# A change to a kernel

A Trainium2 kernel in Tile for eight cores. Each change is traced through the code before it is run; then its result is given, and at the end why.

## The inputs

From the reference program:

~~~python
D_MODEL = 2048
BATCH = 1
SEQ = 256
DEPTH = 2
HEAD_DIM = 128
A_WIDTH = D_MODEL // 2
A_GROUPS = A_WIDTH // 128
CHUNK = 128
B_HEADS = (D_MODEL // 2) // HEAD_DIM
B_WIDTH = B_HEADS * HEAD_DIM
DILATED_PAIRS = ((128, 1), (512, 4), (2048, 16))
ATT_BLOCK = 128
C_HEADS = D_MODEL // HEAD_DIM
C_WIDTH = C_HEADS * HEAD_DIM
D_FF = 4 * D_MODEL
N_EVEN = (DEPTH + 1) // 2
N_ODD = DEPTH // 2
RMS_EPS = 1e-6
LN_EPS = 1e-5
kernel_name = "hybrid_gmlp_dilated_stickbreak_trunk"
_drawn_inputs = setup_float32
def setup_float32(seed: int = 0) -> dict:
    key = jax.random.key(0)
    ks = jax.random.split(key, 16)
    f32 = jnp.float32
    def nrm(k, shape, scale):
        return jax.random.normal(k, shape, f32) * scale
    def gain(k, shape):
        return 1.0 + 0.02 * jax.random.normal(k, shape, f32)
    return {
        "x": jax.random.normal(ks[0], (BATCH, SEQ, D_MODEL), f32),
        "norm_pre_mix": gain(ks[1], (DEPTH, D_MODEL)),
        "norm_post_mix": gain(ks[2], (DEPTH, D_MODEL)),
        "norm_pre_ffn": gain(ks[3], (DEPTH, D_MODEL)),
        "norm_post_ffn": gain(ks[4], (DEPTH, D_MODEL)),
        "ab_w_in": nrm(ks[5], (N_EVEN, D_MODEL, 2 * A_WIDTH + 3 * B_WIDTH), D_MODEL ** -0.5),
        "sgu_ln_g": gain(ks[6], (N_EVEN, A_WIDTH)),
        "sgu_ln_b": nrm(ks[7], (N_EVEN, A_WIDTH), 0.02),
        "sgu_w": nrm(ks[8], (N_EVEN, A_GROUPS, CHUNK, CHUNK), CHUNK ** -0.5),
        "sgu_b": 1.0 + nrm(ks[9], (N_EVEN, A_GROUPS, CHUNK), 0.1),
        "ab_w_out": nrm(ks[10], (N_EVEN, A_WIDTH + B_WIDTH, D_MODEL), (A_WIDTH + B_WIDTH) ** -0.5),
        "sb_w_in": nrm(ks[11], (N_ODD, D_MODEL, 3 * C_WIDTH), D_MODEL ** -0.5),
        "sb_w_out": nrm(ks[12], (N_ODD, C_WIDTH, D_MODEL), C_WIDTH ** -0.5),
        "ffn_w1": nrm(ks[13], (DEPTH, D_MODEL, D_FF), D_MODEL ** -0.5),
        "ffn_w2": nrm(ks[14], (DEPTH, D_FF, D_MODEL), D_FF ** -0.5),
    }
def setup_float32(seed=0):
    import zlib
    import numpy as np
    out = dict(_drawn_inputs(seed))
    spreads = {}
    factors = {'norm_post_mix': 2.941,
     'norm_pre_ffn': 3.245,
     'norm_post_ffn': 10.363,
     'sgu_ln_g': 6.931,
     'sgu_ln_b': 7.124}
    for name, (base, spread) in spreads.items():
        noise = np.random.default_rng([zlib.crc32(name.encode()), seed]).standard_normal(out[name].shape)
        drawn = base * np.exp(spread * noise) if base else spread * noise
        out[name] = __import__('jax').numpy.asarray(drawn.astype(out[name].dtype))
    for name, factor in factors.items():
        out[name] = (out[name] * factor).astype(out[name].dtype)
    return out
def setup_inputs():
    return {k: jnp.asarray(v).astype(jnp.bfloat16) for k, v in setup_float32(0).items()}
~~~

## The kernel

This version passes the check below.

~~~python
import ml_dtypes
import numpy as np
import concourse.bass as bass
import concourse.tile as tile
from concourse import mybir
F32 = mybir.dt.float32
BF16 = mybir.dt.bfloat16
ALU = mybir.AluOpType
ACT = mybir.ActivationFunctionType
AX = mybir.AxisListType
G8 = [list(range(8))]
NEG = -1.0e30
SC = 128.0 ** -0.5
EIGHT = ("core_a", "core_b", "hbm")
def input_shard_spec():
    return {
        "ffn_w1": (None, None, EIGHT),
        "ffn_w2": (None, EIGHT, None),
        "sb_w_out": (None, EIGHT, None),
    }
def _constants():
    p = np.arange(128)
    zsel = np.zeros((128, 240), np.float32)
    zsel[p, 112 + p % 16] = 1.0
    gmean = (p[:, None] % 16 == p[None, :] % 16).astype(np.float32) / 2048.0
    ident = np.eye(128, dtype=np.float32)
    d = p[:, None] + 128 - np.arange(256)[None, :]
    cnt = ((d >= 0) & (d <= 128)).astype(np.int64) + ((d >= 0) & (d % 4 == 0)) + ((d >= 0) & (d % 16 == 0))
    lnc = np.where(cnt > 0, np.log(np.maximum(cnt, 1)), NEG).astype(np.float32)
    dist = np.maximum(d, 0).astype(np.float32)
    negu = np.where(p[:, None] >= p[None, :], -1.0, 0.0).astype(np.float32)
    negone = -np.ones((128, 128), np.float32)
    mneg = np.where(p[:, None] >= p[None, :], NEG, 0.0).astype(np.float32)
    tril_t = (p[:, None] <= p[None, :]).astype(np.float32)
    selln = np.zeros((128, 4), np.float32)
    selln[np.arange(32), np.arange(32) % 4] = 1.0 / 1024.0
    slopes = np.exp2(-(np.arange(8, dtype=np.float32) + 1.0)).astype(np.float32)
    return {
        "gm": gmean,
        "l0": np.concatenate([selln, lnc], axis=1),
        "b0": np.concatenate([ident, tril_t, dist], axis=1).astype(ml_dtypes.bfloat16),
        "b1": np.concatenate([zsel, mneg], axis=1).astype(ml_dtypes.bfloat16),
        "l1": np.concatenate([negu, negone], axis=1),
        "slp": slopes.reshape(8, 1),
    }
def kernel(tc, ins, outs):
    nc = tc.nc
    out = outs[0]
    cst = {n: nc.inline_tensor(np.ascontiguousarray(v), f"c_{n}") for n, v in _constants().items()}
    from contextlib import ExitStack
    es = ExitStack()
    with es:
        P = es.enter_context(tc.sbuf_pool(name="persist", bufs=1))
        W = es.enter_context(tc.sbuf_pool(name="work", bufs=2))
        PA = es.enter_context(tc.psum_pool(name="pacc", bufs=3))
        PT = es.enter_context(tc.psum_pool(name="patt", bufs=2))
        PY = es.enter_context(tc.psum_pool(name="pys", bufs=1))
        PP = es.enter_context(tc.psum_pool(name="ptp", bufs=1))
        PS = es.enter_context(tc.psum_pool(name="psm", bufs=1))
        dep_info = mybir.DependencyInfo(mybir.DependencyClass.Sync, mybir.DependencyReason.DATA)
        chain = []
        def wdma(o, i, depth=4, gate=None):
            d = nc.sync.dma_start(out=o, in_=i)
            if gate is not None:
                tc.add_manual_dep(d.ins, gate.ins.name, dep_info, reason="gate")
            if len(chain) >= depth:
                tc.add_manual_dep(d.ins, chain[-depth].ins.name, dep_info, reason="throttle")
            chain.append(d)
        xb = [P.tile([128, 256], BF16, name=f"xb{h}") for h in range(2)]
        x32 = [P.tile([128, 256], F32, name=f"x32{h}") for h in range(2)]
        gmt = P.tile([128, 128], F32, name="gmt")
        idft = P.tile([128, 128], F32, name="idft")
        cl0 = P.tile([128, 260], F32, name="cl0")
        cb0 = P.tile([128, 512], BF16, name="cb0")
        cb1 = P.tile([128, 368], BF16, name="cb1")
        cl1 = P.tile([128, 256], F32, name="cl1")
        slp = P.tile([128, 1], F32, name="slp")
        gm, idf = gmt[:], idft[:]
        selln, lnc = cl0[0:32, 0:4], cl0[:, 4:260]
        idb, trilt, dist = cb0[:, 0:128], cb0[:, 128:256], cb0[:, 256:512]
        zsel, mneg = cb1[:, 0:240], cb1[:, 240:368]
        negu, negone = cl1[:, 0:128], cl1[:, 128:256]
        gains = {}
        for nm in ("norm_pre_mix", "norm_post_mix", "norm_pre_ffn", "norm_post_ffn"):
            for l in range(2):
                gains[nm, l] = P.tile([128, 256], BF16, name=f"g_{nm}{l}")
        hrecv = [[P.tile([128, 128, 16], BF16, name=f"hr{h}{k}") for k in range(2)] for h in range(2)]
        yrecv = [[P.tile([128, 2048], BF16, name=f"yr{h}{k}") for k in range(2)] for h in range(2)]
        frecv = [P.tile([128, 2048], BF16, name=f"fr{h}") for h in range(2)]
        rst = P.tile([32, 128], F32, name="rst")
        lnr = P.tile([1, 256], BF16, name="lnr")
        bs = P.tile([1, 128], BF16, name="bs")
        wsg = P.tile([128, 128], BF16, name="wsg")
        epsr = P.tile([128, 1], F32, name="epsr")
        ones1 = P.tile([1, 128], BF16, name="ones1")
        cc = es.enter_context(tc.collective(
            replica_groups=G8,
            shared_outs=[t[:] for h in range(2) for k in range(2) for t in (hrecv[h][k], yrecv[h][k])]
            + [frecv[0][:], frecv[1][:], rst[:]],
            sems=32))
        sems = list(cc.sems)
        E = mybir.EngineType
        es.enter_context(tc.manual_schedule(engines={E.PE, E.Activation, E.DVE, E.SP}))
        x = ins["x"]
        def load_gain(eng, nm, l):
            v = ins[nm][l].rearrange("(j c) -> j c", j=8).unsqueeze(1).to_broadcast([8, 16, 256])
            eng.dma_start(out=gains[nm, l][:], in_=v)
        pid = nc.sync.partition_id()
        nc.gpsimd.dma_start(out=cb0[:], in_=cst["b0"][:, :])
        load_gain(nc.scalar, "norm_pre_mix", 0)
        nc.scalar.dma_start(out=gmt[:], in_=cst["gm"][:, :])
        for h in range(2):
            nc.sync.dma_start(out=xb[h][:],
                              in_=x[0][bass.ds(pid * 16 + 128 * h, 16), :].rearrange("t (j c) -> j t c", j=8))
        wv0 = ins["ab_w_in"][0].rearrange("(kt p) (s n) -> p kt s n", p=128, s=5)
        win = {}
        wo_src0 = ins["ab_w_out"][0].rearrange("(s q) n -> q s n", s=2)
        wslot = [P.tile([128, 2, 16, 128], BF16, name=f"mix0_{i}", tag=f"mix{i}") for i in range(3)]
        def load_win(nm, s, qs=(0, 1), gate=None):
            if nm not in win:
                win[nm] = wslot[len(win) // 2][:, len(win) % 2]
            t = win[nm]
            for q in qs:
                wdma(t[:, 8 * q:8 * q + 8, :], wv0[:, 8 * q:8 * q + 8, s, bass.ds(pid * 128, 128)], 3, gate)
        load_win("va", 1)
        load_win("u", 0, (0,))
        wo0 = []
        def load_rest(gate):
            load_win("u", 0, (1,), gate)
            nc.sync.dma_start(out=cl0[:], in_=cst["l0"][:, :])
            nc.sync.dma_start(out=slp[:], in_=cst["slp"][bass.ds(pid, 1), :].to_broadcast([128, 1]))
            load_win("q", 2)
            nc.sync.dma_start(out=wsg[:], in_=ins["sgu_w"][0][bass.ds(pid, 1)].rearrange("o i j -> (o i) j"))
            nc.sync.dma_start(out=lnr[:, 0:128], in_=ins["sgu_ln_g"][0:1, bass.ds(pid * 128, 128)])
            nc.sync.dma_start(out=lnr[:, 128:256], in_=ins["sgu_ln_b"][0:1, bass.ds(pid * 128, 128)])
            nc.sync.dma_start(out=bs[:], in_=ins["sgu_b"][0][bass.ds(pid, 1), :])
            load_win("k", 3)
            load_win("vb", 4)
            for n in range(4):
                t = P.tile([128, 2, 512], BF16, name=f"wo{n}", tag=f"wo{n}")
                wdma(t[:], wo_src0[bass.ds(pid * 128, 128), :, 512 * n:512 * n + 512])
                wo0.append(t)
            nc.sync.dma_start(out=cb1[:], in_=cst["b1"][:, :])
            load_gain(nc.sync, "norm_post_mix", 0)
            load_gain(nc.sync, "norm_pre_ffn", 0)
        class Ffn:
            def __init__(self, l, pieces, depth):
                self.l, self.pieces, self.depth, self.i = l, pieces, depth, 0
                self.w1, self.w2, self.hid, self.part, self.last = [], [], {}, {}, {}
                self.s1 = ins["ffn_w1"][l].rearrange("(kt p) n -> p kt n", p=128)
                self.s2 = ins["ffn_w2"][l].rearrange("(kt p) n -> p kt n", p=128)
            def feed(self, n, gate=None):
                for _ in range(n):
                    c, q = divmod(self.i, self.pieces)
                    if c < 4:
                        if q == 0:
                            self.w1.append(P.tile([128, 16, 256], BF16, name=f"w1_{self.l}{c}", tag=f"w1_{c}"))
                        m = 16 // self.pieces
                        wdma(self.w1[c][:, m * q:m * q + m, :], self.s1[:, m * q:m * q + m, 256 * c:256 * c + 256],
                             self.depth, gate)
                    else:
                        c -= 4
                        if q == 0:
                            self.w2.append(P.tile([128, 8, 512], BF16, name=f"w2_{self.l}{c}", tag=f"w2_{c}"))
                        m = 8 // self.pieces
                        wdma(self.w2[c][:, m * q:m * q + m, :], self.s2[:, m * q:m * q + m, 512 * c:512 * c + 512],
                             self.depth, gate)
                    gate = None
                    self.i += 1
            def up(self, h, hsrc, c, hooks={}):
                if c == 0:
                    self.hid[h] = W.tile([128, 8, 128], BF16, name=f"hid{h}", bufs=1)
                hid = self.hid[h]
                ps = PA.tile([128, 512], F32, name="acc")
                for f in range(2):
                    for kt in range(16):
                        nc.tensor.matmul(ps[:, 128 * f:128 * f + 128], lhsT=self.w1[c][:, kt, 128 * f:128 * f + 128],
                                         rhs=hsrc[:, :, kt], start=(kt == 0), stop=(kt == 15))
                        hooks.get((2 * c + f, kt), lambda: None)()
                    if f == 1:
                        rl = W.tile([128, 256], F32, name="rl")
                        nc.scalar.activation(rl[:], ps[:, 0:256], ACT.Relu)
                        nc.vector.tensor_tensor(hid[:, 2 * c:2 * c + 2, :].rearrange("p a b -> p (a b)"),
                                                rl[:], rl[:], ALU.mult)
                    hooks.get(2 * c + f, lambda: None)()
            def down(self, h, **kw):
                return Reduce(h, [self.hid[h][:, i, :] for i in range(8)], self.w2, 1, **kw)
        def warm(n):
            ps = PA.tile([128, 512], F32, name="acc")
            for _ in range(n):
                nc.tensor.matmul(ps[:], lhsT=idb, rhs=cb0[:], start=True, stop=True)
        def rstd(ss, n):
            ps = PS.tile([128, n], F32, name="ps")
            nc.tensor.matmul(ps[:], lhsT=gm, rhs=ss, start=True, stop=True)
            r = W.tile([128, n], F32, name="rr")
            nc.scalar.activation(r[:], ps[:], ACT.Ln, bias=epsr[:])
            nc.scalar.activation(r[:], r[:], ACT.Exp, scale=-0.5)
            return r
        def sumsq(src, ss):
            junk = W.tile([128, 256], F32, name="junk")
            nc.scalar.activation(junk[:], src, ACT.Square, accum_out=ss)
        def scale_h(h, r, gain):
            hb = W.tile([128, 256], BF16, name="hb")
            nc.vector.scalar_tensor_tensor(hb[:], x32[h][:], r, gain[:], ALU.mult, ALU.mult)
            return hb
        def flip(hb):
            tp = PP.tile([128, 256], BF16, name="tp")
            for c in range(2):
                nc.tensor.transpose(tp[:, 128 * c:128 * c + 128], hb[:, 128 * c:128 * c + 128], idb)
            return tp
        def send_h(tp, dst):
            snd = W.tile([128, 256], BF16, name="snd")
            last = nc.vector.tensor_copy(snd[:].rearrange("p (t j a) -> p a j t", a=2, j=8),
                                  tp[:].rearrange("p (a j t) -> p a j t", a=2, j=8))
            sem = sems.pop(0)
            cc.remote_dma_broadcast_einops(
                dst[:].rearrange("p (r t) k -> p r (t k)", r=8), snd[:], remote_sem=sem, repeat="R p c -> S p R c")
            cc.wait_inc(sem, 16, acquire=[dst[:]])
            return last
        class Norm:
            def __init__(self, red, gpost, gpre=None, dst=None):
                self.h, self.recv, self.gpost, self.gpre, self.dst = red.h, red.recv, gpost, gpre, dst
                self.dve = red.dve
            def s1(self):
                h = self.h
                if self.dve:
                    y = self.recv[:].rearrange("p (r c) -> p r c", r=8)
                    t = W.tile([128, 4, 256], F32, name="ysum", bufs=1)
                    for n in (4, 2, 1):
                        src = y if n == 4 else t
                        nc.vector.tensor_tensor(t[:, 0:n, :], src[:, 0:n, :], src[:, n:2 * n, :], ALU.add)
                    ys = t[:, 0, :]
                else:
                    ys = PY.tile([128, 256], F32, name="ys")
                for j in range(0 if self.dve else 8):
                    nc.tensor.matmul(ys[:], lhsT=zsel[:, 112 - 16 * j:240 - 16 * j],
                                     rhs=self.recv[:, 256 * j:256 * j + 256], start=(j == 0), stop=(j == 7))
                self.ss = xss[h]
                self.yg = W.tile([128, 256], F32, name="yg")
                if self.gpre is None:
                    sumsq(ys[:], self.ss[:, 0:1])
                nc.vector.tensor_tensor(self.yg[:], ys[:], self.gpost[:], ALU.mult)
                if self.gpre is not None:
                    sumsq(ys[:], self.ss[:, 0:1])
                    jv = W.tile([128, 256], F32, name="jv")
                    nc.vector.scalar_tensor_tensor(jv[:], x32[h][:], 2.0, self.yg[:], ALU.mult, ALU.mult,
                                                   accum_out=self.ss[:, 2:3])
                    sumsq(self.yg[:], self.ss[:, 1:2])
            def s2(self):
                self.s2a()
                if self.gpre is not None:
                    self.s2b()
            def s2a(self, mid=lambda: None):
                h = self.h
                n = 1 if self.gpre is None else 4
                ps = PS.tile([128, n], F32, name="ps")
                nc.tensor.matmul(ps[:], lhsT=gm, rhs=self.ss[:, 0:n], start=True, stop=True)
                mid()
                r = W.tile([128, 1], F32, name="rr")
                nc.scalar.activation(r[:], ps[:, 0:1], ACT.Ln, bias=epsr[:])
                nc.scalar.activation(r[:], r[:], ACT.Exp, scale=-0.5)
                if n == 1:
                    xo = W.tile([128, 256], BF16, name="xo")
                    nc.vector.scalar_tensor_tensor(xo[:], self.yg[:], r[:], x32[h][:], ALU.mult, ALU.add)
                    self.fin(xo)
                    return
                m = W.tile([128, 4], F32, name="ms")
                nc.vector.tensor_copy(m[:], ps[:])
                na = W.tile([128, 1], F32, name="na")
                nc.vector.tensor_scalar_mul(na[:], m[:, 3:4], -1.0)
                self.ae = W.tile([128, 1], F32, name="ae")
                nc.vector.tensor_scalar_add(self.ae[:], m[:, 3:4], 1e-6)
                v = W.tile([128, 1], F32, name="mv")
                nc.vector.scalar_tensor_tensor(v[:], m[:, 1:2], r[:], m[:, 2:3], ALU.mult, ALU.add)
                nc.vector.scalar_tensor_tensor(v[:], v[:], r[:], na[:], ALU.mult, ALU.max)
                nc.vector.scalar_tensor_tensor(x32[h][:], self.yg[:], r[:], x32[h][:], ALU.mult, ALU.add)
                self.r, self.v = r, v
            def s2b(self):
                h, r, v = self.h, self.r, self.v
                r2 = W.tile([128, 1], F32, name="r2")
                nc.scalar.activation(r2[:], v[:], ACT.Ln, bias=self.ae[:])
                nc.scalar.activation(r2[:], r2[:], ACT.Exp, scale=-0.5)
                self.hb = scale_h(h, r2[:], self.gpre)
            def s4(self):
                self.s4t()
                self.s4c()
                self.s5()
            def s4t(self):
                self.tp = flip(self.hb)
            def s4c(self):
                self.sent = send_h(self.tp, self.dst)
            def s5(self):
                xss[self.h] = W.tile([128, 4], F32, name=f"ss{self.h}")
                sumsq(x32[self.h][:], xss[self.h][:, 3:4])
            def fin(self, xo):
                h = self.h
                np_ = 1 + h
                w = 2048 // np_
                for i in range(np_):
                    sem = sems.pop(0)
                    dst = frecv[h][:, w * i:w * i + w]
                    cc.remote_dma_broadcast_einops(dst, xo[128 // np_ * i:128 // np_ * (i + 1), :], remote_sem=sem,
                                                   repeat="R (j t) c -> S (R t) (j c)", sizes={"t": 16})
                    cc.wait_inc(sem, 16, acquire=[dst])
                    eng = nc.scalar if i else nc.sync
                    eng.dma_start(out=out[0][128 * h:128 * h + 128, w * i:w * i + w], in_=dst)
        class Reduce:
            def __init__(self, h, lhs, wchunks, k, widths=(512, 512, 512, 512), pieces=(2, 2), evac="avav", hooks={},
                         defer=(), dve=False):
                self.dve = dve
                self.recv, self.sends, self.evacs, self.h, self.k = yrecv[h][k], [], [], h, k
                self.part = W.tile([128, 2048], BF16, name=f"part{h}", bufs=1)
                nk = len(lhs)
                ends = [sum(pieces[:i + 1]) for i in range(len(pieces))]
                col = done = 0
                for idx, w in enumerate(widths):
                    n, off = divmod(col, 512)
                    ps = PA.tile([128, 512], F32, name="acc")
                    for i in range(nk):
                        nc.tensor.matmul(ps[:, 0:w], lhsT=lhs[i], rhs=wchunks[n][:, i, off:off + w],
                                         start=(i == 0), stop=(i == nk - 1))
                        hooks.get((8 + n, i), lambda: None)()
                    o = self.part[:, col:col + w]
                    self.evacs.append((nc.scalar.copy if evac[idx] == "a" else nc.vector.tensor_copy)(o, ps[:, 0:w]))
                    col += w
                    if idx + 1 in ends:
                        self.sends.append((done, col))
                        if len(self.sends) - 1 not in defer:
                            self.send(len(self.sends) - 1)
                        done = col
                    if off + w == 512:
                        hooks.get(8 + n, lambda: None)()
            def send(self, i):
                a, b = self.sends[i]
                sem = sems.pop(0)
                if self.dve:
                    dst = self.recv[a // 16:b // 16, :].rearrange("p (r c) -> p r c", r=8)
                    cc.remote_dma_broadcast_einops(dst, self.part[:, a:b], remote_sem=sem,
                                                   rearrange="R (S t) (j c) -> S (j t) R c", sizes={"t": 16, "c": 256})
                else:
                    dst = self.recv[:, a:b]
                    cc.remote_dma_broadcast_einops(dst, self.part[:, a:b], remote_sem=sem,
                                                   rearrange="R (S t) c -> S (R t) c")
                cc.wait_inc(sem, 16, acquire=[dst])
        nc.vector.memset(epsr[:], 1e-6)
        nc.vector.memset(ones1[:], 1.0)
        xss = [W.tile([128, 4], F32, name=f"ss{h}") for h in range(2)]
        nc.vector.tensor_copy(idf, idb)
        nc.scalar.preload_act_table_set("natural_log_exp_and_others")
        warm(2)
        r0 = []
        for h in range(2):
            if h == 0:
                sumsq(xb[h][:], xss[h][:, 3:4])
            else:
                jv = W.tile([128, 256], F32, name="jv")
                nc.vector.scalar_tensor_tensor(jv[:], xb[h][:], 1.0, xb[h][:], ALU.mult, ALU.mult,
                                               accum_out=xss[h][:, 3:4])
            r0.append(rstd(xss[h][:, 3:4], 1))
        hs = [hrecv[0][0], hrecv[1][0]]
        for h in range(2):
            hb = W.tile([128, 256], BF16, name="hb")
            nc.vector.scalar_tensor_tensor(hb[:], xb[h][:], r0[h][:], gains["norm_pre_mix", 0][:], ALU.mult, ALU.mult)
            gate = send_h(flip(hb), hs[h])
            warm(1 + 5 * h)
        for h in range(2):
            nc.vector.tensor_copy(x32[h][:], xb[h][:])
        load_rest(gate)
        def block(w, tok, ps=None, qs=(0, 1), split=True):
            if ps is None:
                ps = PA.tile([128, 512], F32, name="acc")
            order = [(q, h) for q in range(2) for h in range(2)] if split else [(q, h) for h in range(2) for q in range(2)]
            for i, (q, h) in enumerate(order):
                if q not in qs:
                    continue
                for kt in range(8 * q, 8 * q + 8):
                    a, b = hs[h][:, :, kt], w[:, kt, :]
                    nc.tensor.matmul(ps[:, 128 * h:128 * h + 128], lhsT=a if tok else b, rhs=b if tok else a,
                                     start=(i == 0 and kt == 0), stop=(kt == 15), skip_group_check=True)
            return ps
        ps = block(win["va"], True, split=False)
        vg = P.tile([128, 2, 128], F32, name="vg")
        st = P.tile([128, 4], F32, name="st")
        for h in range(2):
            nc.scalar.activation(vg[:, h, :], ps[:, 128 * h:128 * h + 128], ACT.Gelu, accum_out=st[:, 2 * h:2 * h + 1])
            jk = W.tile([128, 128], F32, name="jk")
            nc.scalar.activation(jk[:], vg[:, h, :], ACT.Square, accum_out=st[:, 2 * h + 1:2 * h + 2])
        psu = block(win["u"], False, qs=(0,))
        pst = PS.tile([4, 128], F32, name="ps")
        nc.tensor.matmul(pst[:], lhsT=st[:], rhs=idf, start=True, stop=True)
        stT = P.tile([4, 128], F32, name="stT")
        nc.vector.tensor_copy(stT[:], pst[:])
        sem = sems.pop(0)
        cc.remote_dma_broadcast_einops(rst[:], stT[:], remote_sem=sem, repeat="R p c -> S (R p) c")
        cc.wait_inc(sem, 16, acquire=[rst[:]])
        block(win["u"], False, psu, qs=(1,))
        ug = P.tile([128, 256], F32, name="ug")
        nc.scalar.activation(ug[:], psu[:, 0:256], ACT.Gelu)
        nc.scalar.preload_act_table_set("natural_log_exp_and_others")
        bias = P.tile([128, 256], F32, name="bias")
        nslp = P.tile([128, 1], F32, name="nslp")
        nc.vector.tensor_scalar_mul(nslp[:], slp[:], -1.0)
        nc.vector.scalar_tensor_tensor(bias[:], dist, nslp[:], lnc, ALU.mult, ALU.add)
        ps = block(win["q"], False)
        qT = P.tile([128, 256], BF16, name="qT")
        nc.vector.tensor_copy(qT[:], ps[:, 0:256])
        wt = P.tile([128, 128], BF16, name="wt")
        tpw = PP.tile([128, 256], BF16, name="tp")
        nc.tensor.transpose(tpw[:, 0:128], wsg[:], idb)
        nc.vector.tensor_tensor(wt[:], tpw[:, 0:128], trilt, ALU.mult)
        lnw = PY.tile([128, 256], F32, name="ys")
        nc.tensor.matmul(lnw[:], lhsT=ones1[:], rhs=lnr[:], start=True, stop=True)
        psl = PS.tile([128, 4], F32, name="ps")
        nc.tensor.matmul(psl[:], lhsT=rst[:], rhs=selln, start=True, stop=True)
        lst = P.tile([128, 2, 2], F32, name="lst")
        nc.vector.tensor_copy(lst[:].rearrange("p a b -> p (a b)"), psl[:])
        var = P.tile([128, 2], F32, name="var")
        nc.vector.tensor_tensor(var[:], lst[:, :, 0], lst[:, :, 0], ALU.mult)
        nc.vector.tensor_tensor(var[:], lst[:, :, 1], var[:], ALU.subtract)
        nc.vector.tensor_scalar(var[:], var[:], 0.0, 1e-5, ALU.max, ALU.add)
        nc.scalar.activation(var[:], var[:], ACT.Ln)
        nc.scalar.activation(var[:], var[:], ACT.Exp, scale=-0.5)
        vn = P.tile([128, 2, 128], F32, name="vn")
        vb16 = P.tile([128, 2, 128], BF16, name="vb16")
        for h in range(2):
            nc.vector.scalar_tensor_tensor(vn[:, h, :], vg[:, h, :], lst[:, h, 0:1], lnw[:, 0:128], ALU.subtract, ALU.mult)
            nc.vector.scalar_tensor_tensor(vb16[:, h, :], vn[:, h, :], var[:, h:h + 1], lnw[:, 128:256], ALU.mult, ALU.add)
        ps = block(win["k"], False)
        kT = P.tile([128, 256], BF16, name="kT")
        nc.vector.tensor_copy(kT[:], ps[:, 0:256])
        mix = PA.tile([128, 512], F32, name="acc")
        aT = P.tile([128, 256], BF16, name="aT")
        for h in range(2):
            o = mix[:, 128 * h:128 * h + 128]
            nc.tensor.matmul(o, lhsT=vb16[:, h, :], rhs=wt[:], start=True, stop=False)
            nc.tensor.matmul(o, lhsT=ones1[:], rhs=bs[:], start=False, stop=True)
        sps = []
        for h in range(2):
            nk = 128 * (h + 1)
            sp = PT.tile([128, 512], F32, name="att")
            nc.tensor.matmul(sp[:, 0:nk], lhsT=qT[:, 128 * h:128 * h + 128], rhs=kT[:, 0:nk], start=True, stop=True)
            sps.append(sp)
        psv = [PA.tile([128, 512], F32, name="acc") for _ in range(2)]
        def vb_part(h, qs):
            for kt in [8 * q + i for q in qs for i in range(8)]:
                nc.tensor.matmul(psv[h][:, 0:128], lhsT=hs[h][:, :, kt], rhs=win["vb"][:, kt, :],
                                 start=(kt == 0), stop=(kt == 15))
        vb_part(0, (0,))
        vb_part(1, (0,))
        vb_part(0, (1,))
        vv = P.tile([128, 256], BF16, name="vv")
        oT = P.tile([128, 256], BF16, name="oT")
        class Soft:
            def __init__(self, h):
                self.h, self.nk = h, 128 * (h + 1)
            def max_(self):
                h, nk = self.h, self.nk
                s = W.tile([128, 256], F32, name="s")
                nc.vector.scalar_tensor_tensor(s[:, 0:nk], sps[h][:, 0:nk], SC, bias[:, 256 - nk:256], ALU.mult, ALU.add)
                nm = W.tile([128, 1], F32, name="nm")
                nc.vector.tensor_reduce(nm[:], s[:, 0:nk], AX.X, ALU.max, negate=True)
                self.s, self.nm = s, nm
            def exp_(self):
                nk, s, nm = self.nk, self.s, self.nm
                self.den = W.tile([128, 1], F32, name="den")
                self.e = W.tile([128, 256], F32, name="e")
                nc.scalar.activation(self.e[:, 0:nk], s[:, 0:nk], ACT.Exp, bias=nm[:], accum_out=self.den[:])
            def div_(self):
                nk = self.nk
                rd = W.tile([128, 1], F32, name="rd")
                nc.vector.reciprocal(rd[:], self.den[:])
                self.pb = pb = W.tile([128, 256], BF16, name="pb")
                nc.vector.tensor_scalar_mul(pb[:, 0:nk], self.e[:, 0:nk], rd[:])
            def tp_(self):
                pb = self.pb
                self.tp = PP.tile([128, 256], BF16, name="tp")
                for b in range(self.h + 1):
                    nc.tensor.transpose(self.tp[:, 128 * b:128 * b + 128], pb[:, 128 * b:128 * b + 128], idb)
            def pt_(self, copy):
                nk = self.nk
                self.pt = W.tile([128, 256], BF16, name="pt")
                copy(self.pt[:, 0:nk], self.tp[:, 0:nk])
            def pv_(self, copy):
                h, pt = self.h, self.pt
                po = PT.tile([128, 512], F32, name="att")
                for b in range(h + 1):
                    nc.tensor.matmul(po[:, 0:128], lhsT=vv[:, 128 * b:128 * b + 128], rhs=pt[:, 128 * b:128 * b + 128],
                                     start=(b == 0), stop=(b == h))
                copy(oT[:, 128 * h:128 * h + 128], po[:, 0:128])
        def mid(red, l, kind):
            h = red.h
            if kind == "mix":
                return Norm(red, gains["norm_post_mix", l], gains["norm_pre_ffn", l], hrecv[h][1])
            return Norm(red, gains["norm_post_ffn", l], gains["norm_pre_mix", l + 1], hrecv[h][0])
        HALF = (512, 512, 512, 256, 256)
        fA, fB = Soft(0), Soft(1)
        fA.max_()
        fA.exp_()
        nc.vector.tensor_tensor(aT[:], mix[:, 0:256], ug[:], ALU.mult)
        fA.div_()
        fA.tp_()
        nc.scalar.copy(vv[:, 0:128], psv[0][:, 0:128])
        fA.pt_(nc.vector.tensor_copy)
        vb_part(1, (1,))
        fA.pv_(nc.scalar.copy)
        nc.scalar.copy(vv[:, 128:256], psv[1][:, 0:128])
        fB.max_()
        ffn0 = Ffn(0, 4, 4)
        ffn0.feed(1)
        lhs = [[aT[:, 128 * h:128 * h + 128], oT[:, 128 * h:128 * h + 128]] for h in range(2)]
        yA = Reduce(0, lhs[0], wo0, 0, HALF, (1, 1, 1, 2), "avava", {8: fB.exp_})
        ffn0.feed(8, yA.evacs[2])
        fB.div_()
        nA = mid(yA, 0, "mix")
        nA.s1()
        fB.tp_()
        fB.pt_(nc.scalar.copy)
        nA.s2a(lambda: fB.pv_(nc.vector.tensor_copy))
        nA.s2b()
        yB = Reduce(1, lhs[1], wo0, 0, (512,) * 4, (4,), "aaaa", {10: nA.s4t}, (0,))
        nB = mid(yB, 0, "mix")
        nA.s4c()
        yB.send(0)
        ffn0.feed(7, yB.evacs[-1])
        nA.s5()
        warm(9)
        qkv = []
        def load_late():
            for nm, l in (("norm_post_ffn", 0), ("norm_pre_mix", 1), ("norm_post_mix", 1), ("norm_pre_ffn", 1),
                          ("norm_post_ffn", 1)):
                load_gain(nc.sync, nm, l)
            nc.sync.dma_start(out=cl1[:], in_=cst["l1"][:, :])
            sbw = ins["sb_w_in"][0].rearrange("(kt p) (s n) -> p kt s n", p=128, s=3)
            for s in range(3):
                t = P.tile([128, 16, 256], BF16, name=f"qkv{s}", tag=f"mix{s}")
                for q in range(4):
                    wdma(t[:, 4 * q:4 * q + 4, :], sbw[:, 4 * q:4 * q + 4, s, bass.ds(pid * 256, 256)], 3)
                qkv.append(t)
        hk = {(1, 8): nB.s1, (2, 15): nB.s2, (5, 3): nB.s4}
        for c in range(4):
            ffn0.up(0, nA.dst, c, hk)
        ffn0.feed(16, nB.sent)
        load_late()
        for c in range(3):
            ffn0.up(1, nB.dst, c)
        yA = ffn0.down(0)
        wo1 = []
        sbo = ins["sb_w_out"][0].rearrange("(s p) n -> p s n", p=128)
        for n in range(4):
            t = P.tile([128, 2, 512], BF16, name=f"wo1{n}", tag=f"wo{n}")
            wdma(t[:], sbo[:, :, 512 * n:512 * n + 512], 3)
            wo1.append(t)
        nA = mid(yA, 0, "ffn")
        hk = {(8, 0): nA.s1, (8, 6): nA.s2, 9: nA.s4}
        ffn0.up(1, nB.dst, 3, hk)
        yB = ffn0.down(1, widths=HALF, pieces=(2, 1, 2), evac="avava", hooks=hk)
        ffn1 = Ffn(1, 4, 3)
        ffn1.feed(9)
        nB = mid(yB, 0, "ffn")
        q1, k1, v1 = {}, {}, {}
        def col_half(h, s, hd, ps):
            for kt in range(16):
                nc.tensor.matmul(ps[:, 128 * hd:128 * hd + 128], lhsT=qkv[s][:, kt, 128 * hd:128 * hd + 128],
                                 rhs=hrecv[h][0][:, :, kt], start=(kt == 0), stop=(kt == 15))
        def qk_half(h, mid_hook=None):
            ps = PA.tile([128, 512], F32, name="acc")
            for hd in range(2):
                col_half(h, 0, hd, ps)
            q1[h] = P.tile([128, 256], BF16, name=f"q1{h}")
            nc.vector.tensor_scalar_mul(q1[h][:], ps[:, 0:256], SC)
            ps = PA.tile([128, 512], F32, name="acc")
            col_half(h, 1, 0, ps)
            if mid_hook:
                mid_hook()
            col_half(h, 1, 1, ps)
            k1[h] = P.tile([128, 256], BF16, name=f"k1{h}")
            nc.scalar.copy(k1[h][:], ps[:, 0:256])
        def v_part(h, kts, ps=None):
            if ps is None:
                ps = PA.tile([128, 512], F32, name="acc")
            for kt in kts:
                nc.tensor.matmul(ps[:, 0:256], lhsT=hrecv[h][0][:, :, kt], rhs=qkv[2][:, kt, :],
                                 start=(kt == 0), stop=(kt == 15))
            return ps
        def v_copy(h, ps):
            v1[h] = P.tile([128, 256], BF16, name=f"v1{h}")
            nc.vector.tensor_copy(v1[h][:], ps[:, 0:256])
        class Stick:
            def __init__(self, h):
                self.h = h
                self.blocks = [h] if h == 0 else [1, 0]
            def z_(self):
                h = self.h
                self.z, self.sp, self.w = {}, {}, {}
                for b in self.blocks:
                    z = self.z[b] = PT.tile([128, 512], F32, name="att")
                    for hd in range(2):
                        o = z[:, 128 * hd:128 * hd + 128]
                        nc.tensor.matmul(o, lhsT=k1[b][:, 128 * hd:128 * hd + 128],
                                         rhs=q1[h][:, 128 * hd:128 * hd + 128],
                                         start=(hd == 0), stop=(b != h), skip_group_check=True)
                        if b == h:
                            nc.tensor.matmul(o, lhsT=idb, rhs=mneg, start=False, stop=True, skip_group_check=True)
                self.e = {}
                for b in self.blocks:
                    a = W.tile([128, 256], F32, name=f"sa{b}", bufs=1)
                    nc.scalar.activation(a[:], self.z[b][:, 0:256], ACT.Abs)
                    self.e[b] = a
            def e_(self):
                e = self.e
                for b in self.blocks:
                    nc.scalar.activation(e[b][:], e[b][:], ACT.Exp, scale=-1.0)
            def ln_(self):
                e = self.e
                for b in self.blocks:
                    nc.scalar.activation(e[b][:], e[b][:], ACT.Ln, bias=1.0)
            def sp_(self, blocks=None):
                e = self.e
                for b in blocks or self.blocks:
                    self.sp[b] = W.tile([128, 256], F32, name=f"ssp{b}", bufs=1)
                    nc.vector.scalar_tensor_tensor(self.sp[b][:], self.z[b][:, 0:256], 0.0, e[b][:], ALU.max, ALU.add)
            def u_(self):
                h = self.h
                for b in self.blocks:
                    o = self.z[b][:, 0:256]
                    if b != h:
                        nc.tensor.matmul(o, lhsT=negone, rhs=self.sp[h][:], start=False, stop=False,
                                         skip_group_check=True)
                    nc.tensor.matmul(o, lhsT=negu, rhs=self.sp[b][:], start=False, stop=True, skip_group_check=True)
                    self.w[b] = W.tile([128, 256], BF16, name=f"sw{b}", bufs=1)
                    nc.scalar.activation(self.w[b][:], o, ACT.Exp)
            def pv_(self):
                h = self.h
                po = PA.tile([128, 512], F32, name="acc")
                nb = len(self.blocks)
                for i, b in enumerate(self.blocks):
                    for hd in range(2):
                        nc.tensor.matmul(po[:, 128 * hd:128 * hd + 128], lhsT=v1[b][:, 128 * hd:128 * hd + 128],
                                         rhs=self.w[b][:, 128 * hd:128 * hd + 128],
                                         start=(i == 0 and hd == 0), stop=(i == nb - 1), skip_group_check=True)
                o1 = P.tile([128, 256], BF16, name=f"o1{h}")
                nc.scalar.copy(o1[:], po[:, 0:256])
                self.o = [o1[:, 0:128], o1[:, 128:256]]
        def warm_y(n):
            ps = PY.tile([128, 256], F32, name="ys")
            for _ in range(n):
                nc.tensor.matmul(ps[:], lhsT=idb, rhs=cb0[:, 0:256], start=True, stop=True)
        sA, sB = Stick(0), Stick(1)
        qk_half(0, nB.s1)
        ps = v_part(0, range(6))
        sA.z_()
        nB.s2a()
        sA.e_()
        sA.ln_()
        v_part(0, range(6, 16), ps)
        sA.sp_()
        nB.s2b()
        v_copy(0, ps)
        warm_y(2)
        sA.u_()
        warm_y(2)
        nB.s4t()
        nB.s4c()
        ffn1.feed(1, nB.sent)
        warm_y(2)
        sA.pv_()
        warm_y(3)
        yA = Reduce(0, sA.o, wo1, 0, HALF, (2, 1, 2), "avava")
        nB.s5()
        ffn1.feed(7, yA.evacs[-1])
        nA = mid(yA, 1, "mix")
        qk_half(1, nA.s1)
        ps = v_part(1, range(3))
        nA.s2a()
        sB.z_()
        v_part(1, range(3, 8), ps)
        nA.s2b()
        sB.e_()
        v_part(1, range(8, 16), ps)
        nA.s4t()
        sB.ln_()
        nA.s4c()
        ffn1.feed(6, nA.sent)
        sB.sp_([1, 0])
        v_copy(1, ps)
        warm_y(6)
        sB.u_()
        ffn1.up(0, nA.dst, 0, {0: sB.pv_})
        nA.s5()
        yB = Reduce(1, sB.o, wo1, 0, dve=True)
        ffn1.feed(9, yB.evacs[-1])
        nB = mid(yB, 1, "mix")
        hk = {4: nB.s1, 7: nB.s2a, (8, 3): nB.s2b, (9, 0): nB.s4}
        for c in range(1, 4):
            ffn1.up(0, nA.dst, c, hk)
        yA = ffn1.down(0, pieces=(4,), hooks=hk, dve=True)
        nA = Norm(yA, gains["norm_post_ffn", 1])
        hk = {2: nA.s1, 5: nA.s2}
        for c in range(4):
            ffn1.up(1, nB.dst, c, hk)
        yB = ffn1.down(1, widths=(512, 512, 512, 384, 128), pieces=(2, 1, 1, 1), evac="avava")
        nB = Norm(yB, gains["norm_post_ffn", 1])
        nB.s1()
        nB.s2()
~~~

## The check

Each version is built for the chip and then run in the instruction-level simulator with its race detector on. The run must end, and the outputs must be finite and agree with the reference within bounds. A version can fail by a data race, a semaphore race, a deadlock, NaN or inf, wrong values, a read of memory that it has not written, or a refusal by the build. The simulator fills memory that was never written with NaN and refuses most reads of bytes that still belong to an earlier tile. Tile gives a tile its slot at its first write; tiles of one tag take their slots in the order in which the code first writes them, while other ready work may be reordered; a deadlock over slots is found when the kernel is built.

## Change 1, to the kernel above

~~~diff
--- before.py
+++ after.py
@@ -97,7 +97,7 @@
             replica_groups=G8,
             shared_outs=[t[:] for h in range(2) for k in range(2) for t in (hrecv[h][k], yrecv[h][k])]
             + [frecv[0][:], frecv[1][:], rst[:]],
-            sems=32))
+            sems=33))
         sems = list(cc.sems)
         E = mybir.EngineType
         es.enter_context(tc.manual_schedule(engines={E.PE, E.Activation, E.DVE, E.SP}))
@@ -109,9 +109,9 @@
         nc.gpsimd.dma_start(out=cb0[:], in_=cst["b0"][:, :])
         load_gain(nc.scalar, "norm_pre_mix", 0)
         nc.scalar.dma_start(out=gmt[:], in_=cst["gm"][:, :])
-        for h in range(2):
-            nc.sync.dma_start(out=xb[h][:],
-                              in_=x[0][bass.ds(pid * 16 + 128 * h, 16), :].rearrange("t (j c) -> j t c", j=8))
+        pid_a = nc.scalar.partition_id()
+        for h, eng, p in ((0, nc.sync, pid), (1, nc.scalar, pid_a)):
+            eng.dma_start(out=xb[h][:], in_=x[0][bass.ds(p * 16 + 128 * h, 16), :].rearrange("t (j c) -> j t c", j=8))
         wv0 = ins["ab_w_in"][0].rearrange("(kt p) (s n) -> p kt s n", p=128, s=5)
         win = {}
         wo_src0 = ins["ab_w_out"][0].rearrange("(s q) n -> q s n", s=2)
@@ -123,14 +123,13 @@
             for q in qs:
                 wdma(t[:, 8 * q:8 * q + 8, :], wv0[:, 8 * q:8 * q + 8, s, bass.ds(pid * 128, 128)], 3, gate)
         load_win("va", 1)
-        load_win("u", 0, (0,))
+        nc.sync.dma_start(out=cl0[:], in_=cst["l0"][:, :])
+        nc.sync.dma_start(out=slp[:], in_=cst["slp"][bass.ds(pid, 1), :].to_broadcast([128, 1]))
+        nc.sync.dma_start(out=wsg[:], in_=ins["sgu_w"][0][bass.ds(pid, 1)].rearrange("o i j -> (o i) j"))
         wo0 = []
         def load_rest(gate):
-            load_win("u", 0, (1,), gate)
-            nc.sync.dma_start(out=cl0[:], in_=cst["l0"][:, :])
-            nc.sync.dma_start(out=slp[:], in_=cst["slp"][bass.ds(pid, 1), :].to_broadcast([128, 1]))
+            load_win("u", 0, (0, 1), gate)
             load_win("q", 2)
-            nc.sync.dma_start(out=wsg[:], in_=ins["sgu_w"][0][bass.ds(pid, 1)].rearrange("o i j -> (o i) j"))
             nc.sync.dma_start(out=lnr[:, 0:128], in_=ins["sgu_ln_g"][0:1, bass.ds(pid * 128, 128)])
             nc.sync.dma_start(out=lnr[:, 128:256], in_=ins["sgu_ln_b"][0:1, bass.ds(pid * 128, 128)])
             nc.sync.dma_start(out=bs[:], in_=ins["sgu_b"][0][bass.ds(pid, 1), :])
@@ -334,6 +333,7 @@
                 a, b = self.sends[i]
                 sem = sems.pop(0)
                 if self.dve:
+                    assert a % 512 == 0 and b % 512 == 0
                     dst = self.recv[a // 16:b // 16, :].rearrange("p (r c) -> p r c", r=8)
                     cc.remote_dma_broadcast_einops(dst, self.part[:, a:b], remote_sem=sem,
                                                    rearrange="R (S t) (j c) -> S (j t) R c", sizes={"t": 16, "c": 256})
@@ -347,7 +347,6 @@
         xss = [W.tile([128, 4], F32, name=f"ss{h}") for h in range(2)]
         nc.vector.tensor_copy(idf, idb)
         nc.scalar.preload_act_table_set("natural_log_exp_and_others")
-        warm(2)
         r0 = []
         for h in range(2):
             if h == 0:
@@ -362,7 +361,7 @@
             hb = W.tile([128, 256], BF16, name="hb")
             nc.vector.scalar_tensor_tensor(hb[:], xb[h][:], r0[h][:], gains["norm_pre_mix", 0][:], ALU.mult, ALU.mult)
             gate = send_h(flip(hb), hs[h])
-            warm(1 + 5 * h)
+            warm(1 + 3 * h)
         for h in range(2):
             nc.vector.tensor_copy(x32[h][:], xb[h][:])
         load_rest(gate)
@@ -506,7 +505,6 @@
         nc.scalar.copy(vv[:, 128:256], psv[1][:, 0:128])
         fB.max_()
         ffn0 = Ffn(0, 4, 4)
-        ffn0.feed(1)
         lhs = [[aT[:, 128 * h:128 * h + 128], oT[:, 128 * h:128 * h + 128]] for h in range(2)]
         yA = Reduce(0, lhs[0], wo0, 0, HALF, (1, 1, 1, 2), "avava", {8: fB.exp_})
         ffn0.feed(8, yA.evacs[2])
@@ -521,29 +519,37 @@
         nB = mid(yB, 0, "mix")
         nA.s4c()
         yB.send(0)
-        ffn0.feed(7, yB.evacs[-1])
+        ffn0.feed(8, yB.evacs[-1])
         nA.s5()
         warm(9)
         qkv = []
-        def load_late():
+        def load_late(part, gate=None):
+            if part == 1:
+                for i in range(2, 12):
+                    s, q = divmod(i, 4)
+                    if q == 0:
+                        qkv.append(P.tile([128, 16, 256], BF16, name=f"qkv{s}", tag=f"mix{s}"))
+                    wdma(qkv[s][:, 4 * q:4 * q + 4, :], sbw[:, 4 * q:4 * q + 4, s, bass.ds(pid * 256, 256)], 3, gate)
+                    gate = None
+                return
             for nm, l in (("norm_post_ffn", 0), ("norm_pre_mix", 1), ("norm_post_mix", 1), ("norm_pre_ffn", 1),
                           ("norm_post_ffn", 1)):
                 load_gain(nc.sync, nm, l)
             nc.sync.dma_start(out=cl1[:], in_=cst["l1"][:, :])
-            sbw = ins["sb_w_in"][0].rearrange("(kt p) (s n) -> p kt s n", p=128, s=3)
-            for s in range(3):
-                t = P.tile([128, 16, 256], BF16, name=f"qkv{s}", tag=f"mix{s}")
-                for q in range(4):
-                    wdma(t[:, 4 * q:4 * q + 4, :], sbw[:, 4 * q:4 * q + 4, s, bass.ds(pid * 256, 256)], 3)
-                qkv.append(t)
+            qkv.append(P.tile([128, 16, 256], BF16, name="qkv0", tag="mix0"))
+            for q in range(2):
+                wdma(qkv[0][:, 4 * q:4 * q + 4, :], sbw[:, 4 * q:4 * q + 4, 0, bass.ds(pid * 256, 256)], 3)
+        sbw = ins["sb_w_in"][0].rearrange("(kt p) (s n) -> p kt s n", p=128, s=3)
         hk = {(1, 8): nB.s1, (2, 15): nB.s2, (5, 3): nB.s4}
         for c in range(4):
             ffn0.up(0, nA.dst, c, hk)
-        ffn0.feed(16, nB.sent)
-        load_late()
+        ffn0.feed(2)
+        ffn0.feed(14, nB.sent)
+        load_late(0)
         for c in range(3):
             ffn0.up(1, nB.dst, c)
-        yA = ffn0.down(0)
+        yA = ffn0.down(0, widths=HALF, pieces=(2, 1, 2), evac="avava", dve=True)
+        load_late(1, yA.evacs[-1])
         wo1 = []
         sbo = ins["sb_w_out"][0].rearrange("(s p) n -> p s n", p=128)
         for n in range(4):
@@ -551,7 +557,7 @@
             wdma(t[:], sbo[:, :, 512 * n:512 * n + 512], 3)
             wo1.append(t)
         nA = mid(yA, 0, "ffn")
-        hk = {(8, 0): nA.s1, (8, 6): nA.s2, 9: nA.s4}
+        hk = {7: nA.s1, (9, 4): nA.s2, (10, 6): nA.s4}
         ffn0.up(1, nB.dst, 3, hk)
         yB = ffn0.down(1, widths=HALF, pieces=(2, 1, 2), evac="avava", hooks=hk)
         ffn1 = Ffn(1, 4, 3)
~~~

### Trace

1. The hunks, in order.
- `sems=33`: the pool of collective semaphores grows by one.
- `xb[1]` is loaded from the scalar queue with `pid_a`.
- The loads of `cl0`, `slp` and `wsg` move ahead. Both `u` pieces now sit in `load_rest`, behind the gate.
- An assertion on `a` and `b` enters the `dve` branch of `send`.
- `warm(2)` goes, and `warm(1 + 5 * h)` becomes `warm(1 + 3 * h)`; tag `acc` is touched.
- The `ffn0.feed` counts are split differently: 8, 8, 2, 14.
- `load_late` is split into two parts, touching tags `mix0` to `mix2`.
- `ffn0.down(0)` takes `HALF`, three sends and `dve=True`, touching `yrecv[0][1]`, `ysum` and `part0`.
- The hooks for `nA` move to 7, (9, 4) and (10, 6).

2. Does `sems.pop(0)` run dry? Old count: first `send_h` calls 2, `rst` 1, mix A 4, mix B 1, their `s4` sends 2, `ffn0` down A 2, down B 3, `s4` sends 2, layer 1 mix A 3, mix B 2, `s4` sends 2, `ffn1` down A 1, down B 4, `fin` 1 + 2. That sums to 32. Down A now sends three pieces, so 33 are popped. Each semaphore is used by one send and one `wait_inc(sem, 16, ...)`, so no increment can meet another send's wait. The chip has 256 semaphores per core by the Trainium skill's overview; the builder's own limit for the collective is not printed.

3. `xb[1]` on the scalar queue. The tuple gives `(1, nc.scalar, pid_a)`, with `pid_a = nc.scalar.partition_id()`, so the address value belongs to the issuing engine. Rows `p * 16 + 128` to +16 rearrange to [8, 16, 256], as before. The loop name `p` does not shadow the pool `P`. Its readers are the DVE op with `accum_out=xss[h][:, 3:4]`, the scaling into `hb`, and the copy into `x32`. All come later in the code on a Tile tile, so the dependency is recorded whichever queue issues.

4. Slots of `win`. `load_win("va", 1)` finds length 0 and takes `wslot[0][:, 0]`. `u` finds 1 and takes `wslot[0][:, 1]`; `q`, `k`, `vb` take slot 1 first half, slot 1 second half, slot 2. The placement is unchanged. Can the gate on `u` close a cycle? The gate is the DVE copy in `send_h` for h=1. It needs `xb[1]`, `gmt`, the gain and `cb0`, none of which waits on `u`. `block(win["u"], False, qs=(0,))` is traced after `load_rest`, so its read follows a recorded write. `cl0`, `slp` and `wsg` are single-use persistent tiles, and writing them sooner overwrites nothing.

5. Removing `warm(2)`. Its matmuls wrote an `acc` tile that nobody reads. The first PE work is now the `rstd` matmul on `gm` and `xss`, whose own waits come from Tile. `epsr`, `idf` and the table preload are separate instructions that remain. No consumer loses a wait.

6. The `ffn0` feed. Four pieces times eight chunks is 32; 8 + 8 + 2 + 14 = 32. Before `up(0, ...)` the count is 16, so `w1[0]` to `w1[3]` exist with all pieces. `feed(2)` takes i=16, 17: q=0 appends `w2[0]`, and rows 0 to 3 are filled. `feed(14, nB.sent)` resumes at i=18, q=2, in the same tile, and ends at i=31 in `w2[3]`. `nB.sent` exists because hook (5, 3) ran inside `up(0)` with c=2, f=1. All of `w2` is requested before `down(0)`.

7. `load_late`. `sbw` is assigned before `load_late(0)` runs, so the closure finds it. Part 0 appends `qkv0` and writes q=0, 1. Part 1: i=2 is s=0, q=2 and writes rows 8 to 11; i=4 appends `qkv1`; i=8 appends `qkv2`; i=11 writes its rows 12 to 15. Every row is written once before `qk_half(0)`. The earlier `mix` tiles had their last readers in layer 0's projections.

8. Does the gate `yA.evacs[-1]` stall SP for something that copy needs? It is the fifth evacuation of `down(0)`, on ACT. It needs `w2`, requested earlier on SP, and `hid0`, computed in `up(0)` from `w1` pieces also requested earlier on SP. Layer 0's `norm_post_ffn` and layer 1's `norm_pre_mix` gains are in part 0, also earlier. `wo1` and `ffn1.feed(9)` queue behind the gate but serve only later PE work. No cycle arises.

9. The new `dve` reduce. `HALF` has five widths and `evac="avava"` five letters. With pieces (2, 1, 2) the ends are 2, 3, 5, giving sends (0, 1024), (1024, 1536), (1536, 2048). All bounds are multiples of 512, so the assertion holds. The other `dve` users send (0, 1024), (1024, 2048) and (0, 2048), also fine. Destinations are partitions 0:64, 64:96, 96:128. For 512 columns j=2, t=16, so `(j t)` is 32, matching. Column a lands at partition (a/256)·16 + t, the j, t order of `xb` and `x32`. The three pieces cover all 128 partitions and all eight R segments.

10. `Norm.s1` with `dve`. Widths 4, 2, 1 fold eight segments: bf16 pairs into the F32 `t`, then in place over disjoint source halves, down to `t[:, 0, :]`. Both SBUF inputs start at partition 0, one quadrant. The sum equals what the `zsel` matmuls gave, up to F32 order. `ysum` has `bufs=1`; its next first write is `nB.s1` in layer 1, behind the readers traced here. The DVE reads of `yrecv[0][1]` precede its next remote fill, in `ffn1.down(0)`: that fill needs layer 1's h broadcasts from every core, and each of those follows that core's `nA.s1`.

11. Hook keys. `up(1, nB.dst, 3, hk)` reaches 7 at f=1. In `down(1)`, `(8 + n, i)` reaches (9, 4) and (10, 6) once each, since only n=3 occurs twice. So `s1`, `s2`, `s4` run once, in order, with `self.hb` set before `flip`. Could PE wait forever at (9, 4)? It needs `ss`, produced by ACT and DVE work traced after the final `up` and fed by `down(0)` sends already issued. The second chunk's evacuation is traced after this hook, and the earlier `acc` tiles do not depend on it. At (10, 6) the flip waits on `scale_h`, which stands on DVE before chunk 1's copy. `PS` and `PP` tiles have their own banks.

12. The remote write to `hrecv[0][0]` by `nA.s4`. The old readers are layer 0's projections on each core; the sender has received every core's `ffn0` partial sums, which come after those projections. `xss[0]` is rebound by `s5` after `s2` read it, and column 3 came from the previous `s5`.

13. Weighing: counts, shapes and order all agree. The riskiest new access is the 32-partition remote write into `yrecv[0][1]` with its DVE fold; `cc.wait_inc(sem, 16, acquire=[dst])` on a semaphore of its own closes it. What remains open is only builder limits not printed, such as 33 collective semaphores. The forecast is a pass.

Verdict before the run: it passes the check (chance of passing: 86 in 100).

### Result

The version passed the check.

## Why change 1 passed

A near version read memory that it had not written, or went out of bounds:

~~~text
concourse.bass_interp.WorkerFailure: Worker process crashed during simulation: 1 (exit code 1), 2 (exit code 1), 3 (exit code 1), 4 (exit code 1), 5 (exit code 1), 6 (exit code 1), 7 (exit code 1), 8 (exit code 1)
Worker 1 raised RuntimeError: Attempt to read data for sbuf tensor w1_03_614 (id: 107) accessed memory that's uninitialized
(The other workers' errors are in this exception's `raised`, and on stderr.)
~~~

From that version to this one:

~~~diff
--- before.py
+++ after.py
@@ -520,5 +520,5 @@
         nA.s4c()
         yB.send(0)
-        ffn0.feed(7, yB.evacs[-1])
+        ffn0.feed(8, yB.evacs[-1])
         nA.s5()
         warm(9)
~~~

The place most easily broken is the count of `feed` calls, since `self.i` alone decides which piece is loaded. With `ffn0 = Ffn(0, 4, 4)`, a `w1` chunk takes four pieces of four `kt` rows, so the four chunks need i = 0 to 15. In the code as traced, `ffn0.feed(8, yA.evacs[2])` loads i = 0 to 7 and `ffn0.feed(8, yB.evacs[-1])` loads 8 to 15, ahead of the loop `ffn0.up(0, nA.dst, c, hk)`. Then `feed(2)` and `feed(14, nB.sent)` bring the total to 32, which fills `w2`.

The near version has `ffn0.feed(7, yB.evacs[-1])`. It reaches 15 pieces, so i = 15, rows 12 to 15 of `w1[3]`, is issued only by `feed(2)`, traced after `up(0)` has read `self.w1[c][:, kt, ...]` with c = 3. Tile orders a read only behind writes traced before it, so nothing held that read. The message names `w1_03`, the tile of that chunk. Its total of 31 would also leave the last piece of `w2[3]` unloaded; not run.

The passing kernel before had `ffn0.feed(1)` as well, 1 + 8 + 7 = 16. The rule comes from the code and the message.

On a chip. No chip run of this version is shown, and a pass in the simulator leaves that open.

The trace in hindsight. The forecast was right. Step 6 decided it: "Before `up(0, ...)` the count is 16, so `w1[0]` to `w1[3]` exist with all pieces" is the very fact the near version breaks, and its total of 32 also covers `w2`. Recounted: 32 old semaphores and 33 new, ten pieces in part 1 of `load_late`, sends (0, 1024), (1024, 1536), (1536, 2048); all agree. The pass settles the doubt in steps 2 and 13 about the builder's limit on 33 collective semaphores. Step 13 ranked the `yrecv[0][1]` write as riskiest, while the near failure lay in the place step 6 closed.

To carry over. When a change moves or resizes calls to a loader that advances its own counter, sum the pieces issued before each consumer in code order and compare that with the piece the consumer reads last, then check the grand total.
